# A change to a kernel

A Trainium2 kernel in raw Bass. Each change is traced through the code before it is run; then its result is given, and at the end why.

## The inputs

From the reference program:

~~~python
D_MODEL = 2048
BATCH = 1
SEQ = 256
DEPTH = 1
GLA_HEADS = 4
GLA_KW = D_MODEL // 2
GLA_VW = D_MODEL
GLA_DK = GLA_KW // GLA_HEADS
GLA_DV = GLA_VW // GLA_HEADS
GATE_RANK = 16
GATE_NORM = 16.0
CHUNK = 64
CONV_W = D_MODEL
CONV_K = 3
FFN_HIDDEN = 4 * D_MODEL
EPS = 1e-6
_WIDTHS = (GLA_KW, GLA_KW, GLA_VW, GLA_VW, GATE_RANK, CONV_W, CONV_W, CONV_W, D_MODEL, D_MODEL)
IN_COLS = GLA_KW * 2 + GLA_VW * 2 + GATE_RANK + CONV_W * 3 + D_MODEL * 2
HEAD_DIM = 64
MIX_WIDTH = D_MODEL
N_HEADS_A = (MIX_WIDTH // 2) // HEAD_DIM
N_HEADS_B = (MIX_WIDTH // 2) // HEAD_DIM
WIDTH_A = N_HEADS_A * HEAD_DIM
WIDTH_B = N_HEADS_B * HEAD_DIM
IN_WIDTH = 4 * WIDTH_A + 4 * WIDTH_B
DILATED_CONFIGS = ((128, 1), (512, 4), (2048, 16))
NUM_BUCKETS = 32
T5_MAX_DISTANCE = 1024
GRID_W = 64
NA_ROWS = 8
NA_COLS = 16
NA_COL_BLOCKS = GRID_W // NA_COLS
NA_KEY_COLS = 2 * NA_COLS
DEEPNORM_ALPHA = (2.0 * DEPTH) ** 0.25
DEEPNORM_BETA = (8.0 * DEPTH) ** -0.25
LN_EPS = 1e-5
def setup_inputs(seed=0):
    out = dict(first_inputs(seed))
    for name, value in second_inputs(seed + 1).items():
        if name != "x":
            out[name + "_2"] = value
    return out
def setup_inputs(seed=0):
    import zlib
    import numpy as np
    out = dict(_drawn_inputs(seed))
    spreads = {}
    factors = {'b_gate': 8.0,
     'g_gla_norm': 8.0,
     'g_ffn': 3.442,
     'g_final': 2.777,
     't5_bias_2': 8.0,
     'na_rpb_2': 5.137,
     'ln_bias_2': 2.84}
    for name, (base, spread) in spreads.items():
        noise = np.random.default_rng([zlib.crc32(name.encode()), seed]).standard_normal(out[name].shape)
        drawn = base * np.exp(spread * noise) if base else spread * noise
        out[name] = jnp.asarray(drawn.astype(out[name].dtype))
    for name, factor in factors.items():
        out[name] = (out[name] * factor).astype(out[name].dtype)
    return out
~~~

## The kernel

This version passes the check below. Parts that the changes do not touch are left out, as marked.

~~~python
import numpy as np
import concourse.bass as bass
from concourse import mybir
from contextlib import ExitStack
D = 2048
EPS = 1e-6
LN_EPS = 1e-5
ALPHA = 2.0 ** 0.25
G_MIX, B_GATE, G_GLA, CONV, G_FFN, G_FIN = 0, 16, 24, 28, 76, 92
UNITS = ([("q", j) for j in range(2)] + [("k", j) for j in range(2)] + [("v", j) for j in range(4)]
         + [("ga", j) for j in range(4)] + [("r", j) for j in range(4)] + [("ya", j) for j in range(4)]
         + [(n, j) for j in range(4) for n in ("cc", "cx", "cb")]
         + [("gb", j) for j in range(4)] + [("yb", j) for j in range(4)] + [("wo", j) for j in range(4)]
         + [(n, 4 * q + j) for q in range(4) for n in ("up", "down") for j in range(4)]
         + [(n, g) for g in range(4) for n in ("q2", "k2", "v2")]
         + [("y", g) for g in range(4)] + [("out", j) for j in range(4)])
UI = {key: u for u, key in enumerate(UNITS)}
NS = 4 * len(UNITS)
LATER = {"q": ("turn_qk",), "k": ("turn_qk",), "r": ("turn_r",), "cx": ("turn_cx", "conv0", "conv1"), "cb": ("mul_cb",),
         "yb": ("turn_yb",), "wo": ("turn_wo",), "up": ("turn_up",), "q2": ("none", "turn_qk2"),
         "k2": ("turn_qk2",), "y": ("none", "turn_y")}
LEVELS = (128, 64, 32, 16, 8, 4, 2, 1)
def spans(m):
    if m == 0:
        return [(2, 0, 128)]
    return [(0, 0, 0), (1, 128, 128)]
def jobs(s):
    out = []
    if s in (1, 2):
# ... lines 30 to 49 left out
        out.append(("logsig", 0))
    if s == 22:
        out.append(("scan", 0))
    if s == 23:
        out.append(("gram", -1))
    if 24 <= s < 40:
        m = (s - 24) // 2
        if s % 2 == 0:
            out.append(("land", m - 1))
            out.append(("level", m))
        else:
            out.append(("gram", m))
    if s == 40:
        out.append(("land", 7))
    if 39 <= s < 43:
        out.append(("split_v", s - 39))
    if s == 40:
        out.append(("split_sc", 0))
    if 41 <= s < 45:
        out.append(("mix", s - 41))
    if s == 45:
        out.append(("ro", 0))
    if s == 305:
        out.append(("fetch_gf", 0))
# ... lines 74 to 99 left out
        out.append(("post", s // 4))
    return out
def side_uses(job, a):
    if job in ("t5", "lr", "lr_turn", "lr_back"):
        return [(job,)]
    if job == "gate":
        return [(job, b) for b in range(4)]
    if job == "gram":
        return [(job, a, i) for i in range(len(spans(a)))]
    if job == "mix":
        return [(job, a, t) for t in range(2)]
    if job.startswith("turn") or job == "mul_cb":
        return [("turn", a, b) for b in range(2)]
    if job == "att":
        if a % 2:
            return [("values", (a - 3) // 2)] if a >= 3 else []
        return ([("probs", a - 2), ("probs", a - 1)] if a >= 2 else []) \
            + ([("scores", a), ("scores", a + 1)] if a < 32 else [])
    return []
def tmp_use(job, a):
    if job == "post" and UNITS[a][0] in ("q", "k", "r", "cc", "cb", "yb", "up", "q2", "k2", "y"):
        return [a]
    if job in ("turn_wo", "turn_x2"):
        return [a]
    return []
SN = {}
TN = {}
def number():
    order = [("vg",)] + [("x", g, b) for g in range(4) for b in range(2)] + [("vr",)]
    tmps = []
    for s in range(NS):
        for job, a in jobs(s):
            order += side_uses(job, a)
            tmps += tmp_use(job, a)
    for n, key in enumerate(order):
        SN[key] = n
    for n, u in enumerate(tmps):
        TN[u] = n
    return tmps
TMPS = number()
def two_block_program(nc, T, C, out):
    f32 = mybir.dt.float32
    f32r = mybir.dt.float32r
    u8 = mybir.dt.uint8
    ALU = mybir.AluOpType
    ACT = mybir.ActivationFunctionType
    AX = mybir.AxisListType
    ctx = ExitStack()
    with ctx:
        KB = 1024
# ... lines 150 to 156 left out
        def at(name, reg, off, shape, dt=f32):
            return nc.alloc_sbuf_tensor_at(name, shape, dt, offset=region[reg] + off)
        def small(name, shape, dt=f32, bytes_=4):
            n = bytes_
            for s in shape[1:]:
                n *= s
            t = nc.alloc_sbuf_tensor_at(name, shape, dt, offset=misc[0])
            misc[0] += (n + 31) // 32 * 32
            return t
# ... lines 166 to 170 left out
        tmp = [at(f"tmp{i}", "tmp", 4 * KB * i, [128, 2, 512]) for i in range(3)]
        X0 = at("X0", "X", 0, [128, 2, D])
        QK = at("QK", "X", 0, [128, 8, 256])
        SC = at("SC", "X", 8 * KB, [128, 3, 4, 128])
        X1 = at("X1", "X", 0, [128, 2, D])
        bia = [at(f"bia{i}", "X", 2 * KB * i, [128, 2, 256]) for i in range(2)]
        Sm = [at(f"Sm{i}", "X", 4 * KB + 2 * KB * i, [128, 2, 256]) for i in range(2)]
        PT = [at(f"PT{i}", "X", 8 * KB + 2 * KB * i, [128, 2, 256], f32r) for i in range(2)]
# ... lines 179 to 185 left out
        RB = at("RB", "X", 4 * KB, [16, 7, 128])
        t5t = at("t5t", "X", 8 * KB, [32, 16])
        VR = at("VR", "Y", 12 * KB + 64, [92, 128])
        VG = at("VG", "Y", 12 * KB + 576, [16, 128])
        GA = at("GA", "Y", 0, [128, 2, D])
        YT = at("YT", "Y", 0, [128, 16, 256])
        V = at("V", "V", 0, [128, 2, D])
        zp = at("zp", "V", 0, [128, 4, 258])
        uu = at("uu", "V", 5 * KB, [128, 4, 256])
        GB = at("GB", "V", 0, [128, 2, D])
# ... lines 196 to 199 left out
        qT = at("qT", "B", 0, [128, 8, 256])
        kT = at("kT", "B", 8 * KB, [128, 8, 256])
        cum = at("cum", "B", 16 * KB, [128, 8, 256])
        DD = at("DD", "B", 24 * KB, [128, 8, 256])
        xj = at("xj", "B", 24 * KB, [128, 2, 1024])
# ... lines 205 to 207 left out
        SCh = at("SCh", "X", 0, [128, 3, 4, 128], f32r)
        SCl = at("SCl", "W", 2 * KB, [128, 3, 4, 128], f32r)
# ... lines 210 to 221 left out
        lrn = at("lrn", "W", 5 * KB, [128, 2, 16])
        ident = small("ident", [128, 128])
        lvl = small("lvl", [128, 8, 128], u8, 1)
        VT = small("VT", [128, 108])
        rstd = [small(f"rstd{i}", [128, 2]) for i in range(3)]
        ssq = [small(f"ssq{i}", [128, 2, 4]) for i in range(3)]
        sst = [small(f"sst{i}", [128, 2]) for i in range(3)]
# ... lines 229 to 236 left out
        nmu = small("nmu", [128, 2])
        lvar = small("lvar", [128, 2])
        lrs = small("lrs", [128, 2])
        assert misc[0] <= 229368, misc[0]
        acc = [[ctx.enter_context(nc.psum_tensor(f"acc{i}{t}", [128, 512], f32)) for t in range(2)] for i in range(2)]
        side = [ctx.enter_context(nc.psum_tensor(f"side{i}", [128, 512], f32)) for i in range(4)]
        t5_d = nc.dram_tensor("t5_scratch", [16, 128, 512], f32).ap()
        rb_d = nc.dram_tensor("rb_scratch", [16, 7, 64, 128], f32).ap()
        xs_d = nc.dram_tensor("x_scratch", [256, D], f32).ap()
        def sem(name):
            return ctx.enter_context(nc.semaphore(name))
# ... lines 248 to 250 left out
        s_id, s_vg, s_vr, s_c = sem("s_id"), sem("s_vg"), sem("s_vr"), sem("s_c")
# ... lines 252 to 260 left out
        s_read = [sem(f"s_read{i}") for i in range(4)]
        s_th = sem("s_th")
        s_zero = sem("s_zero")
        s_lvl, s_one, s_z, s_scz, s_z0 = (sem(n) for n in ("s_lvl", "s_one", "s_z", "s_scz", "s_z0"))
        s_sq = [sem(f"s_sq{i}") for i in range(3)]
        s_ms, s_rt, s_rstd = sem("s_ms"), sem("s_rt"), sem("s_rstd")
        s_st, s_gh, s_gl, s_lh = sem("s_st"), sem("s_gh"), sem("s_gl"), sem("s_lh")
        s_vh1, s_vl1, s_sh, s_sl = sem("s_vh1"), sem("s_vl1"), sem("s_sh"), sem("s_sl")
        s_wh, s_wl, s_as, s_g1, s_cum = sem("s_wh"), sem("s_wl"), sem("s_as"), sem("s_g1"), sem("s_cum")
        s_xd, s_er, s_kq = sem("s_xd"), sem("s_er"), sem("s_kq")
        s_rv, s_rq, s_ro, s_rx = sem("s_rv"), sem("s_rq"), sem("s_ro"), sem("s_rx")
        s_cu, s_cm, s_ch, s_cv = sem("s_cu"), sem("s_cm"), sem("s_ch"), sem("s_cv")
        s_yb, s_pq, s_xf = sem("s_yb"), sem("s_pq"), sem("s_xf")
# ... lines 274 to 278 left out
        s_dv, s_ac, s_po = sem("s_dv"), sem("s_ac"), sem("s_po")
        def full(*key):
            n = SN[key]
            return s_full[n % 4], n // 4 + 1
        def seen(*key):
            n = SN[key]
            return s_read[n % 4], n // 4 + 1
        def mm_done(u):
            return s_mm, 4 * u + 4
        def evacuated(u):
            return s_ev[u % 2], 2 * (u // 2) + 2
        def split_done(s):
            return 7 + s if s > 0 else 4
        def arrived(s):
            return s_raw[s % 3], 16 * (s // 3 + (s % 3 > 1))
        def bias_in(h):
            return s_bia[h % 2], sum(32 if i < 16 else 64 for i in range(h % 2, h + 1, 2))
        def tmp_of(u):
            return tmp[TN[u] % 3]
        def tmp_free(u):
            n = TN[u] - 3
            if n < 0:
                return s_lvl, 1
            kind, j = UNITS[TMPS[n]]
            if kind == "wo":
                return s_sq[1], 2 * j + 2
            if kind == "down":
                return s_sq[2], 2 * (j - 12) + 2
            if kind == "cc":
                return full("turn", TMPS[n] + 1, 1)
            return full("turn", TMPS[n], 1)
        def hi_lo_of(u):
            kind, j = UNITS[u]
            if kind in ("ya", "yb", "up", "q2", "k2", "v2", "y"):
                return B_hi, B_lo
            return A_hi, A_lo
# ... lines 315 to 371 left out
        def asf(ap):
            return ap.bitcast(f32)
# ... lines 374 to 377 left out
        def two(ap):
            return ap.rearrange("p (a b) -> p a b", a=2)
        def sync(e):
            def load_x(g):
                e.dma_start(X0[:, :, 512 * g:512 * g + 512], x_v[:, :, 512 * g:512 * g + 512]).then_inc(s_xin[g], 16)
            def load_half(s, i):
                e.dma_start(raw[s][:, 2 * i:2 * i + 2, :], weights(s)[:, 2 * i:2 * i + 2, :]).then_inc(s_first[s][i], 16)
# ... lines 385 to 413 left out
        def pool(e):
# ... lines 415 to 417 left out
            for name in ("b_gate", "g_gla_norm", "conv_w", "g_ffn", "g_final"):
# ... lines 419 to 425 left out
                n = a.shape[0]
                e.dma_start(VR[row:row + n, :], a).then_inc(s_vr, 16)
                row += n
            e.dma_start(tmp[2][:, :, :], C["lvl"].rearrange("p (a m) t -> p a (m t)", a=2)).then_inc(s_c, 16)
            e.dma_start(wlr[:, :, :], w_in[:, 6144:6160].rearrange("(k p) n -> p k n", p=128)).then_inc(s_c, 16)
            e.dma_start(wgu[:, :], T["w_gate_up"][0]).then_inc(s_c, 16)
            e.wait_ge(s_c, 48)
            e.tensor_copy(lvl[:, :, :], tmp[2][:, :, :].rearrange("p a (m t) -> p (a m) t", t=128)).then_inc(s_lvl, 1)
            e.memset(ones[:, :], 1.0).then_inc(s_one, 1)
            e.memset(asf(wgs[:, :]), 0.0).then_inc(s_st, 1)
            e.memset(asf(lrs3[:, :]), 0.0).then_inc(s_st, 1)
            def fetch_bias(h):
                b = h % 2
# ... lines 439 to 531 left out
        def scalar(e):
# ... lines 533 to 538 left out
            def split(s):
                r = s % 3
                e.wait_ge(*arrived(s))
                if s >= 3:
                    e.wait_ge(s_mm, s - 2)
                e.activation(whi[r][:, :, :], raw[r][:, :, :], ACT.Copy).then_inc(s_hi, 1)
            def hi_of(key, dst, b):
                n = SN[key]
                e.wait_ge(*full(*key))
                e.activation(dst[:, 2 * b:2 * b + 2, :], two(side[n % 4][:, :]), ACT.Copy).then_inc(s_th, 1)
            def hi_scaled(key, dst, col, b):
                n = SN[key]
                e.wait_ge(*full(*key))
                for j in range(2):
                    g = VT[:, col + 2 * b + j:col + 2 * b + j + 1]
                    h = e.activation(dst[:, 2 * b + j, :], side[n % 4][:, 256 * j:256 * j + 256], ACT.Copy, scale=g)
                h.then_inc(s_th, 1)
            def split_part(s, k):
                e.wait_ge(s_first[s][k // 2], 16)
                e.activation(whi[s][:, k, :], raw[s][:, k, :], ACT.Copy).then_inc(s_hi, 1)
            def turn_x(g, parts=(0, 1)):
                for b in parts:
                    hi_scaled(("x", g, b), A_hi[:, 4 * g:4 * g + 4, :], G_MIX + 4 * g, b)
            def copies(u, dst, scale):
                for b in range(2):
                    n = SN["turn", u, b]
                    e.wait_ge(*full("turn", u, b))
                    e.activation(dst[:, 2 * b:2 * b + 2, :], two(side[n % 4][:, :]), ACT.Copy,
                                 scale=scale).then_inc(s_read[n % 4], 1)
            def squares(u, i, j):
                tm = tmp_of(u)
                e.wait_ge(*evacuated(u))
                e.wait_ge(*tmp_free(u))
                for t in range(2):
                    e.activation(tm[:, t, :], X1[:, t, 512 * j:512 * j + 512], ACT.Square,
                                 accum_out=ssq[i][:, t, j:j + 1]).then_inc(s_sq[i], 1)
            def root(n):
                e.wait_ge(s_ms, n + 1)
                e.activation(sst[n][:, :], sst[n][:, :], ACT.Sqrt).then_inc(s_rt, 1)
            def post(u):
                kind, j = UNITS[u]
                a0, a1 = acc[u % 2]
                ev = s_ev[u % 2]
                if u < len(UNITS) - 1:
                    e.wait_ge(*mm_done(u))
                if kind in ("q", "k", "cc", "cb", "q2", "k2"):
                    rs = rstd[2] if kind in ("q2", "k2") else rstd[0]
                    e.wait_ge(s_rstd, 3 if kind in ("q2", "k2") else 1)
                    e.wait_ge(*tmp_free(u))
                    e.activation(tmp_of(u)[:, 0, :], a0[:, :], ACT.Copy, scale=rs[:, 0:1]).then_inc(ev, 1)
                elif kind == "v":
                    e.wait_ge(s_rstd, 1)
                    e.activation(V[:, 0, 512 * j:512 * j + 512], a0[:, :], ACT.Copy, scale=rstd[0][:, 0:1]).then_inc(ev, 1)
                elif kind in ("ga", "gb"):
                    if kind == "gb":
                        e.wait_ge(s_cv, 8)
                    dst = GA if kind == "ga" else GB
                    for t in range(2):
                        e.activation(dst[:, t, 512 * j:512 * j + 512], acc[u % 2][t][:, :], ACT.Sigmoid,
                                     scale=rstd[0][:, t:t + 1]).then_inc(ev, 1)
                elif kind in ("r", "y"):
                    rs = rstd[0] if kind == "r" else rstd[2]
                    e.wait_ge(s_rstd, 1 if kind == "r" else 3)
                    e.wait_ge(*tmp_free(u))
                    for t in range(2):
                        e.activation(tmp_of(u)[:, t, :], acc[u % 2][t][:, :], ACT.Silu,
                                     scale=rs[:, t:t + 1]).then_inc(ev, 1)
                elif kind == "up":
                    e.wait_ge(s_rstd, 2)
                    e.wait_ge(*tmp_free(u))
                    e.activation(tmp_of(u)[:, 0, :], a0[:, :], ACT.Relu, scale=rstd[1][:, 0:1]).then_inc(ev, 1)
                elif kind == "v2":
                    if j >= 2:
                        e.wait_ge(*full("values", 4 * (j - 2) + 3))
                    e.wait_ge(s_rstd, 3)
                    for t in range(2):
                        e.activation(vhi[j][:, t, :], acc[u % 2][t][:, :], ACT.Copy,
                                     scale=rstd[2][:, t:t + 1]).then_inc(s_vh, 1)
                elif kind == "out" and j == 2:
                    e.activation(lrs[:, :], sst[2][:, :], ACT.Sqrt).then_inc(s_ac, 1)
# ... lines 619 to 626 left out
            for s in range(NS):
# ... lines 628 to 636 left out
                for job, a in jobs(s):
# ... lines 638 to 675 left out
                    elif job == "logsig":
# ... lines 677 to 680 left out
                        e.wait_ge(s_ac, ac)
                        e.activation(QK[:, :, :], QK[:, :, :], ACT.Exp, scale=-1.0).then_inc(s_ac, 1)
                        ac += 1
                        e.wait_ge(s_ac, ac)
                        e.activation(QK[:, :, :], QK[:, :, :], ACT.Ln, bias=1.0).then_inc(s_as, 1)
                    elif job == "level":
                        w = LEVELS[a]
                        dv = DD[:, :, :].rearrange("p j (n w) -> p (j n) w", w=2 * w)
                        e.wait_ge(s_xd, a + 1)
                        e.activation(dv[:, :, w:2 * w], dv[:, :, w:2 * w], ACT.Exp, scale=1.0 / 16).then_inc(s_er, 1)
                        e.activation(dv[:, :, 0:w], dv[:, :, 0:w], ACT.Exp, scale=-1.0 / 16).then_inc(s_er, 1)
                    elif job == "split_v":
                        c = slice(512 * a, 512 * a + 512)
                        e.wait_ge(s_kq, 16)
                        e.wait_ge(*evacuated(UI["v", a]))
                        e.activation(Vh[:, :, c], V[:, :, c], ACT.Copy).then_inc(s_vh1, 1)
                    elif job == "split_sc":
                        for i in range(2):
                            e.wait_ge(*seen("gram", 7, i))
                        e.activation(SCh[:, :, :, :], SC[:, :, :, :], ACT.Copy).then_inc(s_sh, 1)
                    elif job == "mix":
                        e.wait_ge(*full("mix", a, 1))
                        for t in range(2):
                            n = SN["mix", a, t]
# ... lines 705 to 709 left out
                            e.activation(V[:, t, 512 * a:512 * a + 512], side[n % 4][:, :],
                                         ACT.Copy).then_inc(s_read[n % 4], 1)
                    elif job == "ro":
                        e.wait_ge(s_rv, 1)
# ... lines 714 to 805 left out
        def vector(e):
# ... lines 807 to 810 left out
            def split(s):
                r = s % 3
                e.wait_ge(s_hi, split_done(s))
                e.tensor_tensor(wlo[r][:, :, :], raw[r][:, :, :], asf(whi[r][:, :, :]), ALU.subtract).then_inc(s_lo, 1)
            def lo_of(key, lo, hi, b):
                nonlocal th
                n = SN[key]
                th += 1
                e.wait_ge(s_th, th)
                e.tensor_tensor(lo[:, 2 * b:2 * b + 2, :], two(side[n % 4][:, :]), asf(hi[:, 2 * b:2 * b + 2, :]),
                                ALU.subtract).then_inc(s_read[n % 4], 1)
            def lo_scaled(key, lo, hi, col, b):
                nonlocal th
                n = SN[key]
                th += 1
                e.wait_ge(s_th, th)
                for j in range(2):
                    g = VT[:, col + 2 * b + j:col + 2 * b + j + 1]
                    d = e.scalar_tensor_tensor(out=lo[:, 2 * b + j, :], in0=side[n % 4][:, 256 * j:256 * j + 256], scalar=g,
                                               in1=asf(hi[:, 2 * b + j, :]), op0=ALU.mult, op1=ALU.subtract)
                d.then_inc(s_read[n % 4], 1)
            def split_part(s, k):
                e.wait_ge(s_hi, 4 * s + k + 1)
                e.tensor_tensor(wlo[s][:, k, :], raw[s][:, k, :], asf(whi[s][:, k, :]), ALU.subtract).then_inc(s_lo, 1)
            def turn_x(g, parts=(0, 1)):
                for b in parts:
                    lo_scaled(("x", g, b), A_lo[:, 4 * g:4 * g + 4, :], A_hi[:, 4 * g:4 * g + 4, :], G_MIX + 4 * g, b)
            def rms(n):
                nonlocal dv
                count = (2, 4, 4)[n]
                e.wait_ge(s_sq[n], 2 * count)
                e.tensor_reduce(sst[n][:, :], ssq[n][:, :, 0:count], AX.X, ALU.add).then_inc(s_dv, 1)
                dv += 1
                e.wait_ge(s_dv, dv)
                e.tensor_scalar(sst[n][:, :], sst[n][:, :], 1.0 / D, EPS, ALU.mult, ALU.add).then_inc(s_ms, 1)
                e.wait_ge(s_rt, n + 1)
                e.reciprocal(rstd[n][:, :], sst[n][:, :]).then_inc(s_rstd, 1)
            def land(m):
                for i, (o, ss, t0) in enumerate(spans(m)):
                    n = SN["gram", m, i]
                    ps = side[n % 4][:, :].rearrange("p (h t) -> p h t", h=4)
                    e.wait_ge(*full("gram", m, i))
                    e.wait_ge(s_scz, 1)
                    if m == 0:
                        e.tensor_copy(SC[:, o, :, :], ps).then_inc(s_read[n % 4], 1)
                    else:
                        mk = lvl[:, 7 if m < 0 else m - 1, :].unsqueeze(1).to_broadcast([128, 4, 128])
                        e.wait_ge(s_lvl, 1)
                        e.copy_predicated(SC[:, o, :, :], mk, ps).then_inc(s_read[n % 4], 1)
            def level(m):
                w = LEVELS[m]
                dd = DD[:, :, :].rearrange("p j (n w) -> p (j n) w", w=2 * w)
                qv = QK[:, :, :].rearrange("p j (n w) -> p (j n) w", w=2 * w)
                qt = qT[:, :, :].rearrange("p j (n w) -> p (j n) w", w=2 * w)
                kt = kT[:, :, :].rearrange("p j (n w) -> p (j n) w", w=2 * w)
                if m > 0:
                    e.wait_ge(*full("gram", m - 1, len(spans(m - 1)) - 1))
                else:
                    for b in range(2):
                        e.wait_ge(*seen("turn", UI["k", 1], b))
                e.wait_ge(s_er, 2 * m + 1)
                e.tensor_tensor(qv[:, :, w:2 * w], qt[:, :, w:2 * w], dd[:, :, w:2 * w], ALU.mult).then_inc(s_kq, 1)
                e.wait_ge(s_er, 2 * m + 2)
                e.tensor_tensor(qv[:, :, 0:w], kt[:, :, 0:w], dd[:, :, 0:w], ALU.mult).then_inc(s_kq, 1)
            def post(u):
                nonlocal dv
# ... lines 877 to 882 left out
                if kind in ("q", "k", "cc", "cb", "q2", "k2"):
                    rs = rstd[2] if kind in ("q2", "k2") else rstd[0]
                    e.wait_ge(s_rstd, 3 if kind in ("q2", "k2") else 1)
                    e.wait_ge(*tmp_free(u))
                    e.tensor_scalar(tmp_of(u)[:, 1, :], a1[:, :], rs[:, 1:2], None, ALU.mult).then_inc(ev, 1)
                elif kind == "v":
                    e.tensor_scalar(V[:, 1, cols], a1[:, :], rstd[0][:, 1:2], None, ALU.mult).then_inc(ev, 1)
# ... lines 890 to 948 left out
            def divide(h):
                nonlocal dv
                b = h % 2
                e.wait_ge(s_ex, 2 * h + 2)
                e.reciprocal(rd[b][:, :], den[b][:, :]).then_inc(s_dv, 1)
                dv += 1
                e.wait_ge(s_dv, dv)
                for t in range(2):
                    d = e.tensor_scalar(Sm[b][:, t, :], Sm[b][:, t, :], rd[b][:, t:t + 1], None, ALU.mult)
                d.then_inc(s_pn, 1)
            def finish(t):
                v, r, m = lvar[:, t:t + 1], lrs[:, t:t + 1], nmu[:, t:t + 1]
                e.wait_ge(s_dv, dv)
                e.tensor_scalar(v, mv[:, t, 1:2], LN_EPS, None, ALU.add).then_inc(s_var, 1)
                e.wait_ge(s_sd, t + 1)
                e.reciprocal(r, v).then_inc(s_rs, 1)
                e.wait_ge(s_rs, t + 1)
                e.scalar_tensor_tensor(out=m, in0=mv[:, t, 0:1], scalar=-1.0, in1=r, op0=ALU.mult,
                                       op1=ALU.mult).then_inc(s_nmu, 1)
                e.wait_ge(s_lb, 6)
                for i, c in enumerate(vcols):
                    last_stage(X2[:, t, c], gain_at[i], bias_at[i], t, r)
            def last_stage(xv, gn, bi, t, r):
                nonlocal dv
                e.scalar_tensor_tensor(out=xv, in0=xv, scalar=mv[:, t, 0:1], in1=gn, op0=ALU.subtract,
                                       op1=ALU.mult).then_inc(s_dv, 1)
                dv += 1
                e.wait_ge(s_dv, dv)
                e.scalar_tensor_tensor(out=xv, in0=xv, scalar=r, in1=bi, op0=ALU.mult, op1=ALU.add).then_inc(s_od, 1)
# ... lines 978 to 985 left out
            for s in range(NS):
# ... lines 987 to 996 left out
                for job, a in jobs(s):
# ... lines 998 to 1009 left out
                    elif job == "gate":
                        for b in range(4):
                            n = SN["gate", b]
                            e.wait_ge(*full("gate", b))
                            for j in range(2):
                                k = 2 * b + j
                                z = e.tensor_scalar(DD[:, k, :], side[n % 4][:, 256 * j:256 * j + 256],
                                                    VT[:, B_GATE + k:B_GATE + k + 1], None, ALU.add)
                            z.then_inc(s_read[n % 4], 1)
                    elif job == "logsig":
                        e.wait_ge(s_as, 1)
                        e.scalar_tensor_tensor(out=QK[:, :, :], in0=DD[:, :, :], scalar=0.0, in1=QK[:, :, :], op0=ALU.min,
                                               op1=ALU.subtract).then_inc(s_g1, 1)
                    elif job == "scan":
                        e.wait_ge(s_g1, 1)
                        e.wait_ge(s_one, 1)
                        for k in range(8):
                            c = e.tensor_tensor_scan(cum[:, k, :], ones[:, :], QK[:, k, :], 0.0, ALU.mult, ALU.add)
                        c.then_inc(s_cum, 1)
                    elif job == "land":
                        land(a)
                    elif job == "level":
                        level(a)
                    elif job == "split_v":
                        c = slice(512 * a, 512 * a + 512)
                        e.wait_ge(s_xd, 8)
                        e.wait_ge(s_vh1, a + 1)
                        e.tensor_tensor(Vl[:, :, c], V[:, :, c], asf(Vh[:, :, c]), ALU.subtract).then_inc(s_vl1, 1)
                    elif job == "split_sc":
                        e.wait_ge(s_sh, 1)
                        e.tensor_tensor(SCl[:, :, :, :], SC[:, :, :, :], asf(SCh[:, :, :, :]), ALU.subtract).then_inc(s_sl, 1)
                    elif job == "ro":
                        e.wait_ge(*seen("mix", 3, 1))
                        e.tensor_scalar(ro[:, :, :], sso[:, :, :], 1.0 / 512, EPS, ALU.mult, ALU.add).then_inc(s_rv, 1)
                        e.wait_ge(s_rq, 1)
                        e.reciprocal(ro[:, :, :], ro[:, :, :]).then_inc(s_ro, 1)
# ... lines 1046 to 1143 left out
        def tensor(e):
            def take(key):
                n = SN[key]
                if n >= 4:
                    e.wait_ge(s_read[n % 4], n // 4)
                return side[n % 4], s_full[n % 4]
            def vectors(key, src, n):
                bank, done = take(key)
                e.transpose(bank[:, 0:n], src[:, :], ident[0:n, 0:n]).then_inc(done, 1)
# ... lines 1153 to 1173 left out
            def turn(key, b, src):
                bank, done = take(key)
                for j in range(2):
                    for t in range(2):
                        f = e.transpose(bank[:, 256 * j + 128 * t:256 * j + 128 * t + 128], src(t, 2 * b + j), ident[:, :])
                f.then_inc(done, 1)
            def zeros(n):
                for i in range(n):
                    e.matmul(acc[1][0][:, 0:256], tmp[0][:, 0, 0:128], tmp[0][:, 0, 0:256], start=True, stop=True)
            def turn_x(g):
                for b in range(2):
                    if g > 0 or b > 0:
                        e.wait_ge(s_xin[g], 16)
                    else:
                        e.wait_ge(s_xa, 16)
                    turn(("x", g, b), b, lambda t, j: X0[:, t, 512 * g + 128 * j:512 * g + 128 * j + 128])
            def gram(m):
                if m < 0:
                    for n in range(2):
                        for j in range(2):
                            for b in range(2):
                                e.wait_ge(*seen("turn", UI["qk"[n], j], b))
                    lh, rh = kT, qT
                else:
                    e.wait_ge(s_kq, 2 * m + 2)
                    lh = rh = QK
                for i, (o, ss, t0) in enumerate(spans(m)):
                    bank, done = take(("gram", m, i))
                    for h in range(4):
                        for dd in range(2):
                            j = 2 * h + dd
                            f = e.matmul(bank[:, 128 * h:128 * h + 128], lh[:, j, ss:ss + 128], rh[:, j, t0:t0 + 128],
                                         start=dd == 0, stop=dd == 1)
                    f.then_inc(done, 1)
            def mix(h):
                vh = slice(512 * h, 512 * h + 512)
                if h == 0:
                    e.wait_ge(s_sl, 1)
                e.wait_ge(s_vl1, h + 1)
                for t, pairs in ((0, ((0, 0),)), (1, ((2, 0), (1, 1)))):
                    bank, done = take(("mix", h, t))
                    last = len(pairs) - 1
                    for i, (o, s) in enumerate(pairs):
                        e.matmul(bank[:, :], SCl[:, o, h, :], Vh[:, s, vh], start=i == 0, stop=False)
                        e.matmul(bank[:, :], SCh[:, o, h, :], Vl[:, s, vh], start=False, stop=False)
                        f = e.matmul(bank[:, :], SCh[:, o, h, :], Vh[:, s, vh], start=False, stop=i == last)
                    f.then_inc(done, 1)
            def scores(h):
                g, j = h // 8, (h % 8) // 2
                if h % 8 == 0:
                    for name in ("q2", "k2"):
                        for b in range(2):
                            e.wait_ge(*seen("turn", UI[name, g], b))
                bank0, done0 = take(("scores", h))
                bank1, done1 = take(("scores", h + 1))
# ... lines 1229 to 1239 left out
            def probs(h):
                b = h % 2
                e.wait_ge(s_pn, h + 1)
                bank, done = take(("probs", h))
                for s in range(2):
                    for t in range(2):
                        f = e.transpose(bank[:, 256 * s + 128 * t:256 * s + 128 * t + 128],
                                        Sm[b][:, t, 128 * s:128 * s + 128], ident[:, :])
                f.then_inc(done, 1)
# ... lines 1249 to 1269 left out
            for s in range(NS):
# ... lines 1271 to 1290 left out
                for job, a in jobs(s):
# ... lines 1292 to 1310 left out
                    elif job == "lr_back":
                        e.wait_ge(*seen("lr_turn"))
                        bank, done = take(("lr_back",))
                        for t in range(2):
                            f = e.transpose(bank[0:16, 128 * t:128 * t + 128], lrn[:, t, :], ident[:, :])
                        f.then_inc(done, 1)
                    elif job == "gate":
                        e.wait_ge(*seen("lr_back"))
                        e.wait_ge(s_gl, 1)
                        for b in range(4):
                            bank, done = take(("gate", b))
                            for j in range(2):
                                k = 2 * b + j
                                f = e.matmul(bank[:, 256 * j:256 * j + 256], wgs[:, 128 * k:128 * k + 128], lrs3[:, :],
                                             start=True, stop=True)
                            f.then_inc(done, 1)
                    elif job == "gram":
                        gram(a)
                    elif job == "mix":
                        mix(a)
                    elif job.startswith("turn") or job == "mul_cb":
                        kind, j = UNITS[a]
# ... lines 1333 to 1338 left out
                        else:
                            e.wait_ge(*evacuated(a))
                        if kind in ("wo", "down"):
                            src = X1[:, :, 512 * (j % 4):512 * (j % 4) + 512]
# ... lines 1343 to 1362 left out
def shape_constants():
    c = {"ident": np.eye(128, dtype=np.float32)}
    s, t = np.meshgrid(np.arange(128), np.arange(128), indexing="ij")
    lv = np.zeros((128, 8, 128), np.float32)
    for m, w in enumerate((64, 32, 16, 8, 4, 2, 1)):
        lv[:, m, :] = (s // (2 * w) == t // (2 * w)) & (s % (2 * w) < w) & (t % (2 * w) >= w)
    lv[:, 7, :] = s == t
    c["lvl"] = lv
    rel = np.arange(512) - 255
    half, exact = 16, 8
# ... lines 1373 to 1384 left out
    seen = (sk % 64 >= first) & (sk % 64 < first + 16)
    c["mskb"] = np.where(seen, 0.0, -1e30).astype(np.float32)
    return c
_INS = ["x", "g_mix", "w_in", "w_gate_up", "b_gate", "g_gla_norm", "w_gla_out", "conv_w", "w_conv_out", "w_o", "g_ffn",
        "w_ffn_up", "w_ffn_down", "g_final", "w_in_2", "w_out_2", "t5_bias_2", "na_rpb_2", "ln_gain_2", "ln_bias_2"]
def kernel(**inputs):
# ... lines 1391 to 1396 left out
    for name in _INS:
        a = _np.ascontiguousarray(inputs[name])
        arrays[f"in_{name}"] = a
        T[name] = nc.dram_tensor(f"in_{name}", a.shape, _mybir.dt.from_np(a.dtype), kind="ExternalInput").ap()
    for name, a in shape_constants().items():
        arrays[f"const_{name}"] = a
        C[name] = nc.dram_tensor(f"const_{name}", a.shape, _mybir.dt.from_np(a.dtype), kind="ExternalInput").ap()
    out = nc.dram_tensor("out", (1, 256, 2048), _mybir.dt.float32, kind="ExternalOutput").ap()
# ... lines 1405 to 1408 left out
~~~

## The check

Each version is built for the chip and then run in the instruction-level simulator with its race detector on. The run must end, and the outputs must be finite and agree with the reference within bounds. A version can fail by a data race, a semaphore race, a deadlock, NaN or inf, wrong values, a read of memory that it has not written, or a refusal by the build. The simulator fills memory that was never written with NaN and refuses most reads of bytes that still belong to an earlier tile. The race detector takes semaphore waits and drains, with what follows from them, as order. Queue order serves between TensorE's matmuls and transposes, except in the row-tile case below; on another engine it does not order a compute instruction's write after an earlier compute instruction's read, whatever the distance. It also counts as data races, when nothing orders them, two engines on one PSUM bank and 32-partition quadrant, reads included; two matmuls from different row tiles of one tiling mode into one bank and quadrant; and two Pool instructions in which different Q7 cores both read or both write the same 16 partitions, the cores being counted from each operand's start partition. A wait on an engine's compute instruction covers its earlier compute instructions. Most reads of SBUF or PSUM bytes last written under another tensor's name are refused, padding included.

## Change 1, to the kernel above

~~~diff
--- before.py
+++ after.py
@@ -20,10 +20,6 @@
          "yb": ("turn_yb",), "wo": ("turn_wo",), "up": ("turn_up",), "q2": ("none", "turn_qk2"),
          "k2": ("turn_qk2",), "y": ("none", "turn_y")}
 LEVELS = (128, 64, 32, 16, 8, 4, 2, 1)
-def spans(m):
-    if m == 0:
-        return [(2, 0, 128)]
-    return [(0, 0, 0), (1, 128, 128)]
 def jobs(s):
     out = []
     if s in (1, 2):
@@ -50,12 +46,15 @@
         out.append(("logsig", 0))
     if s == 22:
         out.append(("scan", 0))
+    if s in (12, 16):
+        out.append(("diag", s // 4 - 3))
     if s == 23:
-        out.append(("gram", -1))
+        out.append(("diag_land", 0))
     if 24 <= s < 40:
         m = (s - 24) // 2
         if s % 2 == 0:
-            out.append(("land", m - 1))
+            if m > 0:
+                out.append(("land", m - 1))
             out.append(("level", m))
         else:
             out.append(("gram", m))
@@ -63,11 +62,11 @@
         out.append(("land", 7))
     if 39 <= s < 43:
         out.append(("split_v", s - 39))
-    if s == 40:
+    if s == 41:
         out.append(("split_sc", 0))
-    if 41 <= s < 45:
-        out.append(("mix", s - 41))
-    if s == 45:
+    if 42 <= s < 46:
+        out.append(("mix", s - 42))
+    if s == 46:
         out.append(("ro", 0))
     if s == 305:
         out.append(("fetch_gf", 0))
@@ -100,12 +99,14 @@
         out.append(("post", s // 4))
     return out
 def side_uses(job, a):
+    if job == "split_sc":
+        return [("turn_sc",)]
     if job in ("t5", "lr", "lr_turn", "lr_back"):
         return [(job,)]
     if job == "gate":
         return [(job, b) for b in range(4)]
     if job == "gram":
-        return [(job, a, i) for i in range(len(spans(a)))]
+        return [(job, a)]
     if job == "mix":
         return [(job, a, t) for t in range(2)]
     if job.startswith("turn") or job == "mul_cb":
@@ -171,7 +172,7 @@
         tmp = [at(f"tmp{i}", "tmp", 4 * KB * i, [128, 2, 512]) for i in range(3)]
         X0 = at("X0", "X", 0, [128, 2, D])
         QK = at("QK", "X", 0, [128, 8, 256])
-        SC = at("SC", "X", 8 * KB, [128, 3, 4, 128])
+        SC = at("SC", "X", 8 * KB, [128, 4, 4, 128])
         X1 = at("X1", "X", 0, [128, 2, D])
         bia = [at(f"bia{i}", "X", 2 * KB * i, [128, 2, 256]) for i in range(2)]
         Sm = [at(f"Sm{i}", "X", 4 * KB + 2 * KB * i, [128, 2, 256]) for i in range(2)]
@@ -222,6 +223,7 @@
         lrn = at("lrn", "W", 5 * KB, [128, 2, 16])
         ident = small("ident", [128, 128])
         lvl = small("lvl", [128, 8, 128], u8, 1)
+        dmask = small("dmask", [128, 128], u8, 1)
         VT = small("VT", [128, 108])
         rstd = [small(f"rstd{i}", [128, 2]) for i in range(3)]
         ssq = [small(f"ssq{i}", [128, 2, 4]) for i in range(3)]
@@ -237,6 +239,7 @@
         nmu = small("nmu", [128, 2])
         lvar = small("lvar", [128, 2])
         lrs = small("lrs", [128, 2])
+        dg = small("dg", [128, 2, 4])
         assert misc[0] <= 229368, misc[0]
         acc = [[ctx.enter_context(nc.psum_tensor(f"acc{i}{t}", [128, 512], f32)) for t in range(2)] for i in range(2)]
         side = [ctx.enter_context(nc.psum_tensor(f"side{i}", [128, 512], f32)) for i in range(4)]
@@ -265,9 +268,9 @@
         s_sq = [sem(f"s_sq{i}") for i in range(3)]
         s_ms, s_rt, s_rstd = sem("s_ms"), sem("s_rt"), sem("s_rstd")
         s_st, s_gh, s_gl, s_lh = sem("s_st"), sem("s_gh"), sem("s_gl"), sem("s_lh")
-        s_vh1, s_vl1, s_sh, s_sl = sem("s_vh1"), sem("s_vl1"), sem("s_sh"), sem("s_sl")
+        s_vh1, s_vl1, s_sh, s_sl, s_sc = sem("s_vh1"), sem("s_vl1"), sem("s_sh"), sem("s_sl"), sem("s_sc")
         s_wh, s_wl, s_as, s_g1, s_cum = sem("s_wh"), sem("s_wl"), sem("s_as"), sem("s_g1"), sem("s_cum")
-        s_xd, s_er, s_kq = sem("s_xd"), sem("s_er"), sem("s_kq")
+        s_xd, s_er, s_kq, s_dg = sem("s_xd"), sem("s_er"), sem("s_kq"), sem("s_dg")
         s_rv, s_rq, s_ro, s_rx = sem("s_rv"), sem("s_rq"), sem("s_ro"), sem("s_rx")
         s_cu, s_cm, s_ch, s_cv = sem("s_cu"), sem("s_cm"), sem("s_ch"), sem("s_cv")
         s_yb, s_pq, s_xf = sem("s_yb"), sem("s_pq"), sem("s_xf")
@@ -431,6 +434,8 @@
             e.dma_start(wgu[:, :], T["w_gate_up"][0]).then_inc(s_c, 16)
             e.wait_ge(s_c, 48)
             e.tensor_copy(lvl[:, :, :], tmp[2][:, :, :].rearrange("p a (m t) -> p (a m) t", t=128)).then_inc(s_lvl, 1)
+            e.wait_ge(s_id, 16)
+            e.tensor_copy(dmask[:, :], ident[:, :]).then_inc(s_lvl, 1)
             e.memset(ones[:, :], 1.0).then_inc(s_one, 1)
             e.memset(asf(wgs[:, :]), 0.0).then_inc(s_st, 1)
             e.memset(asf(lrs3[:, :]), 0.0).then_inc(s_st, 1)
@@ -585,6 +590,8 @@
                     rs = rstd[2] if kind in ("q2", "k2") else rstd[0]
                     e.wait_ge(s_rstd, 3 if kind in ("q2", "k2") else 1)
                     e.wait_ge(*tmp_free(u))
+                    if u == UI["k", 1]:
+                        e.wait_ge(s_dg, 1)
                     e.activation(tmp_of(u)[:, 0, :], a0[:, :], ACT.Copy, scale=rs[:, 0:1]).then_inc(ev, 1)
                 elif kind == "v":
                     e.wait_ge(s_rstd, 1)
@@ -600,6 +607,8 @@
                     rs = rstd[0] if kind == "r" else rstd[2]
                     e.wait_ge(s_rstd, 1 if kind == "r" else 3)
                     e.wait_ge(*tmp_free(u))
+                    if u == UI["r", 0]:
+                        e.wait_ge(s_dg, 2)
                     for t in range(2):
                         e.activation(tmp_of(u)[:, t, :], acc[u % 2][t][:, :], ACT.Silu,
                                      scale=rs[:, t:t + 1]).then_inc(ev, 1)
@@ -695,9 +704,9 @@
                         e.wait_ge(*evacuated(UI["v", a]))
                         e.activation(Vh[:, :, c], V[:, :, c], ACT.Copy).then_inc(s_vh1, 1)
                     elif job == "split_sc":
-                        for i in range(2):
-                            e.wait_ge(*seen("gram", 7, i))
-                        e.activation(SCh[:, :, :, :], SC[:, :, :, :], ACT.Copy).then_inc(s_sh, 1)
+                        for o in (0, 2, 1):
+                            e.wait_ge(s_sc, 1 + o % 2)
+                            e.activation(SCh[:, o, :, :], SC[:, o, :, :], ACT.Copy).then_inc(s_sh, 1)
                     elif job == "mix":
                         e.wait_ge(*full("mix", a, 1))
                         for t in range(2):
@@ -845,18 +854,25 @@
                 e.tensor_scalar(sst[n][:, :], sst[n][:, :], 1.0 / D, EPS, ALU.mult, ALU.add).then_inc(s_ms, 1)
                 e.wait_ge(s_rt, n + 1)
                 e.reciprocal(rstd[n][:, :], sst[n][:, :]).then_inc(s_rstd, 1)
+            def diag(j):
+                nonlocal dv
+                e.wait_ge(*evacuated(UI["q", j]))
+                e.wait_ge(*evacuated(UI["k", j]))
+                e.scalar_tensor_tensor(out=xj[:, :, 0:512], in0=tmp_of(UI["q", j])[:, :, :], scalar=0.0625,
+                                       in1=tmp_of(UI["k", j])[:, :, :], op0=ALU.mult, op1=ALU.mult).then_inc(s_dv, 1)
+                dv += 1
+                e.wait_ge(s_dv, dv)
+                e.tensor_reduce(dg[:, :, 2 * j:2 * j + 2], xj[:, :, 0:512].rearrange("p t (h d) -> p t h d", h=2),
+                                AX.X, ALU.add).then_inc(s_dg, 1)
             def land(m):
-                for i, (o, ss, t0) in enumerate(spans(m)):
-                    n = SN["gram", m, i]
-                    ps = side[n % 4][:, :].rearrange("p (h t) -> p h t", h=4)
-                    e.wait_ge(*full("gram", m, i))
-                    e.wait_ge(s_scz, 1)
-                    if m == 0:
-                        e.tensor_copy(SC[:, o, :, :], ps).then_inc(s_read[n % 4], 1)
-                    else:
-                        mk = lvl[:, 7 if m < 0 else m - 1, :].unsqueeze(1).to_broadcast([128, 4, 128])
-                        e.wait_ge(s_lvl, 1)
-                        e.copy_predicated(SC[:, o, :, :], mk, ps).then_inc(s_read[n % 4], 1)
+                n = SN["gram", m]
+                ps = side[n % 4][:, :].rearrange("p (h t) -> p h t", h=4)
+                e.wait_ge(*full("gram", m))
+                if m == 0:
+                    e.tensor_copy(SC[:, 2, :, :], ps).then_inc(s_read[n % 4], 1)
+                else:
+                    mk = lvl[:, m - 1, :].unsqueeze(1).to_broadcast([128, 4, 128])
+                    e.copy_predicated(SC[:, 3, :, :], mk, ps).then_inc(s_read[n % 4], 1)
             def level(m):
                 w = LEVELS[m]
                 dd = DD[:, :, :].rearrange("p j (n w) -> p (j n) w", w=2 * w)
@@ -864,12 +880,20 @@
                 qt = qT[:, :, :].rearrange("p j (n w) -> p (j n) w", w=2 * w)
                 kt = kT[:, :, :].rearrange("p j (n w) -> p (j n) w", w=2 * w)
                 if m > 0:
-                    e.wait_ge(*full("gram", m - 1, len(spans(m - 1)) - 1))
+                    e.wait_ge(*full("gram", m - 1))
                 else:
                     for b in range(2):
                         e.wait_ge(*seen("turn", UI["k", 1], b))
                 e.wait_ge(s_er, 2 * m + 1)
-                e.tensor_tensor(qv[:, :, w:2 * w], qt[:, :, w:2 * w], dd[:, :, w:2 * w], ALU.mult).then_inc(s_kq, 1)
+                if m == 0:
+                    e.tensor_tensor(qv[:, :, w:2 * w], qt[:, :, w:2 * w], dd[:, :, w:2 * w], ALU.mult).then_inc(s_kq, 1)
+                else:
+                    q4, t4, d4 = (x[:, :, :].rearrange("p j (n w) -> p j n w", w=2 * w) for x in (QK, qT, DD))
+                    half = 64 // w
+                    for b in range(2):
+                        to, fr = slice(half * (1 - b), half * (2 - b)), slice(half * b, half * (b + 1))
+                        c = e.tensor_tensor(q4[:, :, to, w:2 * w], t4[:, :, fr, w:2 * w], d4[:, :, fr, w:2 * w], ALU.mult)
+                    c.then_inc(s_kq, 1)
                 e.wait_ge(s_er, 2 * m + 2)
                 e.tensor_tensor(qv[:, :, 0:w], kt[:, :, 0:w], dd[:, :, 0:w], ALU.mult).then_inc(s_kq, 1)
             def post(u):
@@ -1026,6 +1050,17 @@
                         for k in range(8):
                             c = e.tensor_tensor_scan(cum[:, k, :], ones[:, :], QK[:, k, :], 0.0, ALU.mult, ALU.add)
                         c.then_inc(s_cum, 1)
+                    elif job == "diag":
+                        diag(a)
+                    elif job == "diag_land":
+                        e.wait_ge(s_scz, 1)
+                        e.wait_ge(s_lvl, 2)
+                        e.wait_ge(s_dg, 2)
+                        for o in range(2):
+                            e.copy_predicated(SC[:, o, :, :], dmask[:, :].unsqueeze(1).to_broadcast([128, 4, 128]),
+                                              dg[:, o, :].unsqueeze(2).to_broadcast([128, 4, 128])).then_inc(s_dv, 1)
+                            dv += 1
+                        e.wait_ge(s_dv, dv)
                     elif job == "land":
                         land(a)
                     elif job == "level":
@@ -1036,8 +1071,16 @@
                         e.wait_ge(s_vh1, a + 1)
                         e.tensor_tensor(Vl[:, :, c], V[:, :, c], asf(Vh[:, :, c]), ALU.subtract).then_inc(s_vl1, 1)
                     elif job == "split_sc":
-                        e.wait_ge(s_sh, 1)
-                        e.tensor_tensor(SCl[:, :, :, :], SC[:, :, :, :], asf(SCh[:, :, :, :]), ALU.subtract).then_inc(s_sl, 1)
+                        upper = lvl[:, 7, :].unsqueeze(1).to_broadcast([128, 4, 128])
+                        n = SN["turn_sc",]
+                        e.wait_ge(*seen("gram", 7))
+                        e.copy_predicated(SC[:, 0, :, :], upper, SC[:, 3, :, :]).then_inc(s_sc, 1)
+                        e.wait_ge(*full("turn_sc"))
+                        ps = side[n % 4][:, :].rearrange("p (h t) -> p h t", h=4)
+                        e.copy_predicated(SC[:, 1, :, :], upper, ps).then_inc(s_sc, 1)
+                        for i, o in enumerate((0, 2, 1)):
+                            e.wait_ge(s_sh, i + 1)
+                            e.tensor_tensor(SCl[:, o, :, :], SC[:, o, :, :], asf(SCh[:, o, :, :]), ALU.subtract).then_inc(s_sl, 1)
                     elif job == "ro":
                         e.wait_ge(*seen("mix", 3, 1))
                         e.tensor_scalar(ro[:, :, :], sso[:, :, :], 1.0 / 512, EPS, ALU.mult, ALU.add).then_inc(s_rv, 1)
@@ -1188,27 +1231,24 @@
                         e.wait_ge(s_xa, 16)
                     turn(("x", g, b), b, lambda t, j: X0[:, t, 512 * g + 128 * j:512 * g + 128 * j + 128])
             def gram(m):
-                if m < 0:
-                    for n in range(2):
-                        for j in range(2):
-                            for b in range(2):
-                                e.wait_ge(*seen("turn", UI["qk"[n], j], b))
-                    lh, rh = kT, qT
-                else:
-                    e.wait_ge(s_kq, 2 * m + 2)
-                    lh = rh = QK
-                for i, (o, ss, t0) in enumerate(spans(m)):
-                    bank, done = take(("gram", m, i))
-                    for h in range(4):
-                        for dd in range(2):
-                            j = 2 * h + dd
-                            f = e.matmul(bank[:, 128 * h:128 * h + 128], lh[:, j, ss:ss + 128], rh[:, j, t0:t0 + 128],
-                                         start=dd == 0, stop=dd == 1)
-                    f.then_inc(done, 1)
+                w = LEVELS[m]
+                e.wait_ge(s_kq, 2 * m + 2)
+                bank, done = take(("gram", m))
+                for h in range(4):
+                    for dd in range(2):
+                        row = QK[:, 2 * h + dd, :]
+                        f = e.matmul(bank[:, 128 * h:128 * h + 128], row[:, 0:128], row[:, 128:256], start=dd == 0, stop=dd == 1)
+                f.then_inc(done, 1)
+            def turn_sc():
+                e.wait_ge(*seen("gram", 7))
+                bank, done = take(("turn_sc",))
+                for h in range(4):
+                    f = e.transpose(bank[:, 128 * h:128 * h + 128], SC[:, 1, h, :], ident[:, :])
+                f.then_inc(done, 1)
             def mix(h):
                 vh = slice(512 * h, 512 * h + 512)
                 if h == 0:
-                    e.wait_ge(s_sl, 1)
+                    e.wait_ge(s_sl, 3)
                 e.wait_ge(s_vl1, h + 1)
                 for t, pairs in ((0, ((0, 0),)), (1, ((2, 0), (1, 1)))):
                     bank, done = take(("mix", h, t))
@@ -1326,6 +1366,8 @@
                             f.then_inc(done, 1)
                     elif job == "gram":
                         gram(a)
+                    elif job == "split_sc":
+                        turn_sc()
                     elif job == "mix":
                         mix(a)
                     elif job.startswith("turn") or job == "mul_cb":
@@ -1365,7 +1407,8 @@
     s, t = np.meshgrid(np.arange(128), np.arange(128), indexing="ij")
     lv = np.zeros((128, 8, 128), np.float32)
     for m, w in enumerate((64, 32, 16, 8, 4, 2, 1)):
-        lv[:, m, :] = (s // (2 * w) == t // (2 * w)) & (s % (2 * w) < w) & (t % (2 * w) >= w)
+        lv[:, m, :] = (s // (2 * w) == t // (2 * w)) & (s // w != t // w)
+    lv[:, 7, :] = s < t
     lv[:, 7, :] = s == t
     c["lvl"] = lv
     rel = np.arange(512) - 255
~~~

### Trace

1. Hunks in order.
- `spans` is removed.
- `jobs`: `diag` at s=12 and 16, `diag_land` at 23, no `land(-1)`, `split_sc` moves to 41, `mix` to 42..45, `ro` to 46.
- `side_uses`: `split_sc` gains one key `("turn_sc",)`; `gram` has one key per level.
- `SC` grows to [128,4,4,128] at X+8 KB; `dmask` and `dg` are new small tensors.
- Semaphores `s_sc` and `s_dg` are new.
- Pool: waits `s_id`, copies `ident` to `dmask`, second increment of `s_lvl`.
- Scalar: `post` of k1 waits `s_dg` 1 and r0 waits `s_dg` 2; `split_sc` runs in three parts.
- Vector: new `diag`, a `land` of one bank, `level` swaps the q halves, `diag_land`, a new `split_sc`.
- Tensor: one-bank `gram`, new `turn_sc`, `mix` waits `s_sl` 3.
- Constants: two-sided level masks; a line `s < t` precedes the kept line `s == t` for index 7.

2. Space. `SC` is 4·4·128·4 = 8192 bytes, from 8 KB to 16 KB of X; `X0` there is 2·2048·4 = 16 KB, so it ends exactly with the region. `dmask` adds 128 bytes and `dg` 32; the rest of the small-tensor total cannot be formed, and growth is small.

3. `dmask`. `e.wait_ge(s_id, 16)` precedes the copy from `ident`. `tmp_free` waits for `s_lvl` 1, which is the `lvl` copy that read `tmp[2]`, the earlier Pool instruction. `diag_land` waits `s_lvl` 2, so both masks are in place.

4. `tmp` slots. TN gives q0, q1, k0, k1 = 0..3, so slots 0, 1, 2, 0; r0 has 4, slot 1; r1 slot 2; r2 slot 0. Can k1 overwrite q0 before `diag(0)` read it? Scalar waits `s_dg` 1 first. Vector writes its half of k1 in queue order after `diag(0)`, and `e.wait_ge(s_dv, dv)` there already covers the product that read `tmp`. r0 waits `s_dg` 2, which covers both diags, and r1 and r2 follow on the same queue. These reads are ordered.

5. `diag` numbers. The product carries 0.0625 = 1/sqrt(256); each of its 512 columns splits in two heads of 256; `dg[:, :, 2j:2j+2]` takes both. `evacuated` for u=0 is `s_ev[0]` 2 and for u=2 is `s_ev[0]` 4. The reduce waits on `s_dv`. `xj` shares bytes with `DD`: product and reduce both use the name `xj`. The later `DD` write in `gate` waits `full("gate", b)`, which goes through `seen("lr_back")`; the exact placement of that read is in left-out lines.

6. `diag_land`. It waits `s_scz`, `s_lvl` 2, `s_dg` 2, then writes the diagonals of `SC[:, 0]` and `SC[:, 1]`. The zeroing of `SC` is in left-out `pool` lines; whether it reaches `SC[:, 3]` is not visible.

7. `level`. For m=1, w=64, `half` = 1: b=0 gives `to` 1..2 and `fr` 0..1; b=1 gives `to` 0..1 and `fr` 1..2. For m=7, w=1, `half` = 64: to 64..128 from 0..64 and the reverse. So first-half q lands in columns 128..255 and second-half q in 0..127. The last product carries the increment and `gram` waits `2*m + 2`, so both are covered. For m=0, q sits at 128..255 and k at 0..127; `gram(0)` multiplies them into the cross block, and `land(0)` puts it in `SC[:, 2]`. That is right.

8. `gram` for m≥1 multiplies columns 0..127 with 128..255. Entry (s,t) with s<t is k of the first half times q of the first half. With s>t it is q of the second half times k of the second half, that is, the transpose of block 1. Both land in `SC[:, 3]`. The diagonal of index 3 is never landed, since `s // w != t // w` is false there.

9. Bank accounting for `gram`. Each key has one `take`, one `full` increment and one `s_read` increment in `land`. `gram(-1)` and its lands are gone on both sides, and `number()` drops their keys, so the counts stay in step.

10. Bank accounting for `turn_sc`. Let its number be n. Tensor does `take(("turn_sc",))`, which waits `s_read[n % 4]` ≥ n//4, then increments `s_full[n % 4]`. Vector waits `full("turn_sc")` and reads the bank in `e.copy_predicated(SC[:, 1, :, :], upper, ps).then_inc(s_sc, 1)`. Is there any `s_read[n % 4]` increment for this key? The copy increments only `s_sc`; Scalar's `split_sc` waits `s_sc` and increments `s_sh`; the subtracts increment `s_sl`. No branch for this job gives one, and the branches are wholly printed in the diff.

11. Effect. Every other use gives one `s_read` for its own number, as `seen` (n//4 + 1) requires. After uses up to n, `s_read[n % 4]` stands at n//4 where n//4 + 1 would be due. The next user of that bank is number n+4, and its `take` waits for (n+4)//4 = n//4 + 1. If no other side job comes between, n+1..n+8 are the eight `mix` keys, so n+4 is `("mix", 1, 1)`. Could a later use supply the missing count? The next increment on that bank comes only from the reader of n+4, who waits for `s_full` from the Tensor instruction that is blocked. Vector and Scalar need that `full` too, and Tensor's queue stands still. The cycle never opens.

12. Does anything stop the run sooner? `split_sc` itself: `s_sc` reaches 1 after `SC[:, 0]` and 2 after `SC[:, 1]`; Scalar waits 1, 1, 2 for o = 0, 2, 1; Vector waits `s_sh` 1, 2, 3; `mix` waits `s_sl` 3. That closes. `SCh` covers `QK` only after `seen("gram", 7)`. Vector's write of `SC[:, 1]` follows `full("turn_sc")`, so the transposes have read it.

13. Values, behind the hang. `lv[:, 7, :] = s < t` is overwritten by `s == t`, so `upper` is the diagonal mask: the copy into `SC[:, 0]` replaces the diagonal with index 3's and brings no off-diagonal scores. `turn_sc` also transposes `SC[:, 1]`, holding only the diagonal, while block 1's transposed scores are in `SC[:, 3]`. Scores would be wrong, but no output is complete before the stop in step 11.

14. Ranking. The missing `s_read` is certain on every schedule and stops Tensor during `mix`, at run time, before outputs can be compared. Wrong scores come second. An `SC[:, 3]` left unzeroed would show earlier, at `split_sc`, but that rests on an unseen line. The forecast is a hang.

Verdict before the run: it deadlocks (chance of passing: 2 in 100).

### Result

The version deadlocked.

~~~text
DeadlockException: Deadlock detected!
simulate(): machine quiescent with 23 timeline(s) still parked — deadlock:
  core 0 I-1014: parked on SemWait { wait: SyncWait { sync_type: semaphore, id: 138, ant_name: Some("s_full1"), wait_mode: sem_ge_imm, wait_value: Some(11), wait_reg: None }, receive_overhead_ns: 8 }
  core 0 I-1708: parked on SemWait { wait: SyncWait { sync_type: semaphore, id: 138, ant_name: Some("s_full1"), wait_mode: sem_ge_imm, wait_value: Some(10), wait_reg: None }, receive_overhead_ns: 4 }
  core 0 I-272: parked on SemWait { wait: SyncWait { sync_type: semaphore, id: 133, ant_name: Some("s_lo"), wait_mode: sem_ge_imm, wait_value: Some(53), wait_reg: None }, receive_overhead_ns: 0 }
  core 0 I-3878: parked on SemWait { wait: SyncWait { sync_type: semaphore, id: 132, ant_name: Some("s_hi"), wait_mode: sem_ge_imm, wait_value: Some(53), wait_reg: None }, receive_overhead_ns: 7 }
  core 0 I-7198: parked on SemWait { wait: SyncWait { sync_type: semaphore, id: 142, ant_name: Some("s_read1"), wait_mode: sem_ge_imm, wait_value: Some(9), wait_reg: None }, receive_overhead_ns: 29 }
[cut]
~~~

## Trying a fix

Steps 10 and 11 found it: `s_read1` parked at 9 fits number 37, `("mix", 1, 1)`, four after `turn_sc`; `s_full1` 10 is its unfilled bank. The listing is cut. Step 13's mask line and transpose source need mending too.

~~~diff
--- before.py
+++ after.py
@@ -706,5 +706,8 @@
                     elif job == "split_sc":
                         for o in (0, 2, 1):
-                            e.wait_ge(s_sc, 1 + o % 2)
+                            if o == 1:
+                                e.wait_ge(*seen("turn_sc"))
+                            else:
+                                e.wait_ge(s_sc, 1)
                             e.activation(SCh[:, o, :, :], SC[:, o, :, :], ACT.Copy).then_inc(s_sh, 1)
                     elif job == "mix":
@@ -1078,5 +1081,5 @@
                         e.wait_ge(*full("turn_sc"))
                         ps = side[n % 4][:, :].rearrange("p (h t) -> p h t", h=4)
-                        e.copy_predicated(SC[:, 1, :, :], upper, ps).then_inc(s_sc, 1)
+                        e.copy_predicated(SC[:, 1, :, :], upper, ps).then_inc(s_read[n % 4], 1)
                         for i, o in enumerate((0, 2, 1)):
                             e.wait_ge(s_sh, i + 1)
@@ -1244,5 +1247,5 @@
                 bank, done = take(("turn_sc",))
                 for h in range(4):
-                    f = e.transpose(bank[:, 128 * h:128 * h + 128], SC[:, 1, h, :], ident[:, :])
+                    f = e.transpose(bank[:, 128 * h:128 * h + 128], SC[:, 3, h, :], ident[:, :])
                 f.then_inc(done, 1)
             def mix(h):
@@ -1410,5 +1413,4 @@
         lv[:, m, :] = (s // (2 * w) == t // (2 * w)) & (s // w != t // w)
     lv[:, 7, :] = s < t
-    lv[:, 7, :] = s == t
     c["lvl"] = lv
     rel = np.arange(512) - 255
~~~

The copy out of the bank now gives the missing count, and Scalar waits for that same count before it reads `SC[:, 1]`, so `take` for number 37 opens. With `s < t` kept and index 3 transposed, both diagonal blocks get their scores. The main risk is the diagonal of `SC[:, 3]`, which the copy into `SC[:, 0]` reads with the rest: it must have been written by left-out lines, likely a memset of all of `SC`. A pass is likely. Chance of passing: 86 in 100.

The patched version passed the check.

The run confirms that with the patch the program ends and its outputs agree with the reference; the patched version was not run on a chip. It cures the fault: the copy that frees the bank now counts in `s_read`, and Scalar's new wait covers the same copy as before, so no overlap and no part of the change is given up. The mask and transpose hunks were not run alone. The forecast's memset of all of `SC` is a guess at left-out lines; the pass agrees with it.

## Why change 1 failed

One `s_read` increment per numbered use decides the case; the rule comes from the code, where `take` waits for n // 4 of them. Before the change, each printed use for these jobs paired its `take` with an `s_read` increment on the instruction that read the bank. The unmet wait is a real semaphore wait, so a chip would hang too: the Trainium skill's page Debugging Trainium Hangs names unsatisfiable semaphore waits as a cause.

The trace in hindsight. Steps 10 and 11 decided it, and they hold.

Step 11 assumed no other side job between `turn_sc` and `mix`, with `jobs` partly left out; the parked values agree with that. Steps 5 and 6 left the placement of the `DD` write and the zeroing of `SC[:, 3]` to unseen lines. The patched version keeps both, and its run met no fault there.

The failing run ended before any output could show the wrong scores of step 13. The patched version has neither cause: it drops `lv[:, 7, :] = s == t` and transposes `SC[:, 3, h, :]`. The wrong scores alone: not run.

To carry over. When a new job takes a slot in a numbered rotation of PSUM banks, check that the bank's own read semaphore, and not only a private one, gets the one increment due for that use, from the last read or from something ordered after it, and work out which later use waits for that count.
